# A change to a kernel

A Trainium2 kernel in Tile for eight cores. Each change is traced through the code before it is run; then its result is given, and at the end why.

## The inputs

From the reference program:

~~~python
D_MODEL = 1024
BATCH = 1
SEQ = 1024
DEPTH = 2
CHUNK = 64
N_A = max(1, DEPTH // 2)
N_B = DEPTH - N_A
GDN_HEADS = 8
GDN_HEAD_DIM = 128
GDN_WIDTH = GDN_HEADS * GDN_HEAD_DIM
CONV_WIDTH = 4
SB_HEADS = 16
SB_HEAD_DIM = 64
SB_WIDTH = SB_HEADS * SB_HEAD_DIM
Q_BLOCK = 128
EPS = 1e-6
kernel_name = "yoco_gdn_stickbreaking_trunk"
_drawn_inputs = setup_float32
def setup_float32(seed: int = 0) -> dict:
    key = jax.random.key(0)
    ks = jax.random.split(key, 24)
    D = D_MODEL
    nrm = lambda k, shape, s: jax.random.normal(k, shape, jnp.float32) * s
    dt = jnp.exp(jax.random.uniform(ks[8], (N_A, GDN_HEADS), minval=np.log(1e-3), maxval=np.log(1e-1)))
    return {
        "x": nrm(ks[0], (BATCH, SEQ, D), 1.0),
        "c": nrm(ks[1], (BATCH, D), 1.0),
        "norm_g": 1.0 + nrm(ks[2], (DEPTH, D), 0.02),
        "w_ada": nrm(ks[3], (DEPTH, D, 3 * D), 0.5 * D ** -0.5),
        "b_ada": nrm(ks[4], (DEPTH, 3 * D), 0.02),
        "w_in_a": nrm(ks[5], (N_A, D, 4 * GDN_WIDTH + 2 * GDN_HEADS), D ** -0.5),
        "conv_w_a": nrm(ks[6], (N_A, CONV_WIDTH, 3 * GDN_WIDTH), CONV_WIDTH ** -0.5),
        "a_log_a": jnp.log(jax.random.uniform(ks[7], (N_A, GDN_HEADS), minval=1.0, maxval=16.0)),
        "dt_bias_a": dt + jnp.log(-jnp.expm1(-dt)),
        "o_gain_a": 1.0 + nrm(ks[9], (N_A, GDN_HEAD_DIM), 0.02),
        "w_out_a": nrm(ks[10], (N_A, GDN_WIDTH, D), GDN_WIDTH ** -0.5),
        "kv_norm_g": 1.0 + nrm(ks[11], (D,), 0.02),
        "w_ada_kv": nrm(ks[12], (D, 2 * D), 0.5 * D ** -0.5),
        "b_ada_kv": nrm(ks[13], (2 * D,), 0.02),
        "w_kv": nrm(ks[14], (D, 2 * SB_WIDTH), D ** -0.5),
        "k_gain": 1.0 + nrm(ks[15], (SB_HEAD_DIM,), 0.02),
        "w_in_b": nrm(ks[16], (N_B, D, 2 * SB_WIDTH), D ** -0.5),
        "q_gain_b": 1.0 + nrm(ks[17], (N_B, SB_HEAD_DIM), 0.02),
        "w_out_b": nrm(ks[18], (N_B, SB_WIDTH, D), SB_WIDTH ** -0.5),
    }
def setup_float32(seed=0):
    import zlib
    import numpy as np
    out = dict(_drawn_inputs(seed))
    spreads = {}
    factors = {'norm_g': 7.725,
     'b_ada': 2.929,
     'o_gain_a': 8.0,
     'kv_norm_g': 8.0,
     'b_ada_kv': 8.0,
     'k_gain': 8.0,
     'q_gain_b': 8.0}
    for name, (base, spread) in spreads.items():
        noise = np.random.default_rng([zlib.crc32(name.encode()), seed]).standard_normal(out[name].shape)
        drawn = base * np.exp(spread * noise) if base else spread * noise
        out[name] = __import__('jax').numpy.asarray(drawn.astype(out[name].dtype))
    for name, factor in factors.items():
        out[name] = (out[name] * factor).astype(out[name].dtype)
    return out
def setup_inputs():
    return {k: jnp.asarray(v).astype(jnp.bfloat16) for k, v in setup_float32(0).items()}
~~~

## The kernel

This version passes the check below. Parts that the changes do not touch are left out, as marked.

~~~python
from concourse import mybir
import concourse.bass as bass
from concourse.libnrt import get_dma_mask_from_physical
from concourse.replica_groups import PhysicalAddress, logical_to_physical_core_id
ACT = mybir.ActivationFunctionType
OP = mybir.AluOpType
AX = mybir.AxisListType
ET_ = mybir.EngineType
BF = mybir.dt.bfloat16
HF = mybir.dt.float16
F32 = mybir.dt.float32
G8 = [list(range(8))]
AXES = ("core_a", "core_b", "hbm")
def input_shard_spec():
    return {
        "w_ada": (None, None, AXES),
        "w_ada_kv": (None, AXES),
        "a_log_a": (None, AXES),
        "dt_bias_a": (None, AXES),
    }
def kernel(tc, ins, outs):
    nc = tc.nc
    with tc.manual_schedule(engines={ET_.PE, ET_.SP}):
        body(tc, nc, ins, outs)
def phys_of(arm, rank):
    chip = arm.logical - arm.logical % 8
    return logical_to_physical_core_id(chip + rank, arm.node_id_4, trn_type="TRN2")
def to_root(arm, rank):
    return PhysicalAddress.from_phys(phys_of(arm, rank), node_id=arm.node_id_4)
def engines_of(arm, rank):
    return get_dma_mask_from_physical(int(arm) % 128, phys_of(arm, rank))
def arrivals(arm):
    here = phys_of(arm, 0)
    return sum(bin(get_dma_mask_from_physical(phys_of(arm, r), here)).count("1") for r in range(8))
def run_interleaved(main, fill, n=1):
    for _ in main:
        for _ in range(n):
            next(fill, None)
    for _ in fill:
        pass
def body(tc, nc, ins, outs):
    V, S, P, T, Y = nc.vector, nc.scalar, nc.gpsimd, nc.tensor, nc.sync
    out = outs[0]
    pools = {}
    def open_pool(name, **kw):
        cm = tc.sbuf_pool(name=name, **kw)
        pools[name] = cm
        return cm.__enter__()
    def close_pool(name):
        pools.pop(name).__exit__(None, None, None)
    sb = open_pool("sb", bufs=1)
    wk = open_pool("wk", bufs=2)
    pp_cm = tc.psum_pool(name="ps", bufs=8)
    pp = pp_cm.__enter__()
    pa = open_pool("pa", bufs=1)
    def bank(dt=F32, n=None):
        return pp.tile([128, n or (512 if dt == F32 else 1024)], dt, name="b", tag="b")
    def t_(shape, dt, name, tag=None, pool=None, at=None):
        if at is None:
            return (pool or sb).tile(shape, dt, name=name, tag=tag or name)
        return pa.tile(shape, dt, name=name, tag=tag or name, offset=at)
    def flat(ap):
        return ap.rearrange("p a b -> p (a b)")
    def after(ins_, dep, reason):
        tc.add_manual_dep(ins_.ins, dep.ins.name, mybir.DependencyInfo(mybir.DependencyClass.Sync, mybir.DependencyReason.DATA), reason=reason)
    O_X = 0
    O_H = O_X + 16384
    O_W = O_H + 16384
    O_A0 = O_W + 8256
    O_PRE = O_A0 + 6144
    O_ACT = O_PRE + 6336
    O_DG = O_ACT + 6144
    O_ET = O_DG + 3072
    O_M1 = O_ET + 4096
    O_STG = O_M1 + 10240
    O_G0 = O_STG + 6144
    O_TH = O_G0 + 2048
    x = ins["x"]
    def rows(ap):
        return ap.rearrange("(a b) -> a b", b=128)
    start = tc.manual_schedule(engines={ET_.PE, ET_.SP, ET_.Pool, ET_.DVE, ET_.Activation})
    start.__enter__()
    RC = t_([8, 128], BF, "RC", at=O_PRE + 4096)
    Y.dma_start(out=RC[:], in_=rows(ins["c"][0, :]))
    wada_src = ins["w_ada"].rearrange("l (k p) c -> p k l c", p=128)
    wada0 = t_([128, 8, 384], BF, "wada0", at=O_A0)
    Y.dma_start(out=wada0[:], in_=wada_src[:, :, 0, :])
    R0 = t_([32, 128], BF, "R0", at=O_PRE + 4352)
    Y.dma_start(out=R0[0:24, :], in_=rows(ins["b_ada"][0, :]))
    Y.dma_start(out=R0[24:32, :], in_=rows(ins["norm_g"][0, :]))
    pid = Y.partition_id()
    xown = t_([128, 1024], BF, "xown")
    Y.dma_start(out=xown[:], in_=x[0, bass.ds(pid * 128, 128), :])
    xt = [t_([128, 1024], BF, f"x{i}", at=O_X + 2048 * i) for i in range(8)]
    def load_x(i):
        return Y.dma_start(out=xt[i][:], in_=x[0, 128 * i : 128 * i + 128, :])
    for i in range(4):
        load_x(i)
    zer = t_([128, 512], BF, "zer", at=O_PRE + 2048 * 3)
    V.memset(zer[:], 0.0)
    def warm(n, w=512, src=None):
        wb = bank()
        z = zer if src is None else src
        for _ in range(n):
            T.matmul(wb[:, 0:w], lhsT=z[:, 0:128], rhs=z[:, 0:w], start=True, stop=True)
    mod0 = t_([128, 8, 4], F32, "mod0")
    cc0 = tc.collective(replica_groups=G8, shared_outs=[mod0[:]], sems=1)
    cc = cc0.__enter__()
    warm(6)
    idn = t_([128, 128], BF, "idn")
    P.memset(idn[:], 0.0)
    P.affine_select(out=idn[:], in_=idn[:], pattern=[[-1, 128]], compare_op=OP.not_equal, fill=1.0, base=0, channel_multiplier=1)
    idh = t_([128, 128], HF, "idh")
    V.tensor_copy(idh[:], idn[:])
    mhalf = t_([128, 16], F32, "mhalf")
    P.memset(mhalf[:], -0.5)
    ones = t_([128, 128], BF, "ones")
    P.memset(ones[:], 1.0)
    U = t_([128, 128], BF, "U")
    P.affine_select(out=U[:], in_=ones[:], pattern=[[1, 128]], compare_op=OP.is_ge, fill=0.0, base=0, channel_multiplier=-1)
    NU = t_([128, 128], BF, "NU")
    P.tensor_scalar(NU[:], U[:], -1.0, None, OP.mult)
    SU = t_([128, 128], HF, "SU")
    P.affine_select(out=SU[:], in_=ones[:], pattern=[[1, 128]], compare_op=OP.is_ge, fill=0.0, base=-1, channel_multiplier=-1)
    z1 = wk.tile([128, 128], BF, name="dgt", tag="dgt", bufs=4)
# ... lines 126 to 131 left out
    def make_mask(b_):
        m = wk.tile([128, 64], HF, name="mw", tag="mw")
        n2 = 64 // b_
        P.memset(m[:], 1.0)
        mv = m[:].rearrange("p (g j) -> p g j", j=b_)
        P.affine_select(out=mv, in_=mv, pattern=[[-2 * b_, n2], [0, b_]], compare_op=OP.is_ge, fill=0.0, base=-b_, channel_multiplier=1)
        P.affine_select(out=mv, in_=mv, pattern=[[2 * b_, n2], [0, b_]], compare_op=OP.is_ge, fill=0.0, base=2 * b_ - 1, channel_multiplier=-1)
        m4 = t_([128, 256], HF, f"mm{b_}")
        P.tensor_copy(m4[:].rearrange("p (a b) -> p a b", a=4), m[:].unsqueeze(1).to_broadcast([128, 4, 64]))
        masks[b_] = m4
    rc = bank(BF)
    T.transpose(rc[:, 0:8], RC[:], idn[0:8, 0:8])
    thc = t_([128, 8], F32, "thc")
    S.activation(thc[:], rc[:, 0:8], ACT.Tanh, scale=0.5)
    ca = t_([128, 8], HF, "ca")
    V.scalar_tensor_tensor(ca[:], thc[:], 1.0, rc[:, 0:8], OP.add, OP.mult)
    warm(8)
    mp = bank()
    for j in range(3):
        for k in range(8):
            T.matmul(mp[:, j : j + 1], lhsT=wada0[:, k, 128 * j : 128 * j + 128], rhs=ca[:, k : k + 1], start=(k == 0), stop=(k == 7))
    LV = (1, 2, 4, 8, 16, 32, 64)
    ev = t_([128, 7], F32, "ev")
    for l, b_ in enumerate(LV):
        V.reduce_sum(ev[:, l : l + 1], idn[:].rearrange("p (g h j) -> p g h j", h=2, j=b_)[:, :, 0, :], AX.XY)
    Ys = [t_([128, 4, 128], HF, f"Y{h}") for h in range(2)]
    for h in range(2):
        V.memset(Ys[h][:], 0.0)
    dt32 = t_([128, 2], F32, "dt32")
    xs = [t_([128, 1024], HF, f"xs{i}", at=O_STG + 2048 * i if i < 3 else O_M1 + 2048 * (i - 3)) for i in range(8)]
    def rsqrt_(o, i_, scale):
        n = i_.shape[1]
        P.tensor_scalar(o, i_, scale, 1e-6, OP.mult, OP.add)
        P.tensor_tensor(o, o, mhalf[:, 0:n], OP.pow)
    mod0s = t_([128, 4], F32, "mod0s")
    ssx = t_([128, 3], F32, "ssx")
    jx = [t_([128, 512], BF, f"jx{i}", at=O_PRE + 1024 * i) for i in range(2)]
    S.activation(jx[0][:], xown[:, 0:512], ACT.Square, accum_out=ssx[:, 0:1])
    V.scalar_tensor_tensor(jx[1][:], xown[:, 512:1024], 1.0, xown[:, 512:1024], OP.mult, OP.mult, accum_out=ssx[:, 1:2])
    rs_op = P.tensor_tensor(ssx[:, 2:3], ssx[:, 0:1], ssx[:, 1:2], OP.add)
    rsqrt_(mod0s[:, 3:4], ssx[:, 2:3], 1.0 / 1024)
    V.tensor_scalar(mod0s[:, 0:3], mp[:, 0:3], 0.5, None, OP.mult)
    (r,) = cc.sems
    cc.remote_dma_broadcast_einops(mod0[:], mod0s[:], remote_sem=r, repeat="R p f -> S p R f")
    cc.wait_inc(r, 16, acquire=[mod0[:]])
    cc0.__exit__(None, None, None)
    trig0 = cc.last_trigger
    def behind(d, dep=None):
        after(d, trig0 if dep is None else dep, "behind a send")
    for i in range(4, 8):
        behind(load_x(i), rs_op)
    wz = t_([128, 8, 130], BF, "wz", at=O_W)
    wq3 = [t_([128, 8, 128], BF, f"wq{q}", at=O_W + 2112 + 2048 * q) for q in range(3)]
    wina = ins["w_in_a"][0, :, :].rearrange("(k p) c -> p k c", p=128)
    RCW = t_([12, 128], BF, "RCW")
    cw = ins["conv_w_a"][0, :, :]
    for qi in (1, 0, 2):
        behind(Y.dma_start(out=RCW[4 * qi : 4 * qi + 4, :], in_=cw[:, bass.ds(pid * 128 + 1024 * qi, 128)]))
    dtf = t_([128, 2], BF, "sc2")
    behind(Y.dma_start(out=dtf[:, 0:1], in_=ins["a_log_a"][0:1, 0:1].to_broadcast([128, 1])))
    behind(Y.dma_start(out=dtf[:, 1:2], in_=ins["dt_bias_a"][0:1, 0:1].to_broadcast([128, 1])))
    for j in range(2):
        behind(Y.dma_start(out=wz[:, :, 128 + j : 129 + j], in_=wina[:, :, bass.ds(pid + 4096 + 8 * j, 1)]))
    behind(Y.dma_start(out=wz[:, :, 0:128], in_=wina[:, :, bass.ds(pid * 128 + 3072, 128)]))
    for q in (1, 0, 2):
        behind(Y.dma_start(out=wq3[q][:], in_=wina[:, :, bass.ds(pid * 128 + 1024 * q, 128)]))
    rp0 = bank(BF)
    T.transpose(rp0[:, 0:32], R0[:], idn[0:32, 0:32])
    RT0 = t_([128, 32], F32, "RT0")
    V.tensor_copy(RT0[:], rp0[:, 0:32])
    warm(4)
    rsx = mod0[:, :, 3]
    m0 = t_([128, 24], F32, "m0")
    sc0 = t_([128, 8], F32, "sc0")
    def scale_x(i, eng):
        if eng is S:
            S.activation(xs[i][:], xt[i][:], ACT.Copy, scale=mod0[:, i, 3:4])
            return
        eng.tensor_scalar(xs[i][:], xt[i][:], mod0[:, i, 3:4], None, OP.mult)
    for b_ in LV:
        make_mask(b_)
    scale_x(0, V)
    scale_x(1, S)
    scale_x(2, V)
    V.tensor_tensor(m0[:].rearrange("p (r j) -> p r j", j=3), mod0[:, :, 0:3], RT0[:, 0:24].rearrange("p (r j) -> p r j", j=3), OP.add)
    V.scalar_tensor_tensor(sc0[:], m0[:, 8:16], 1.0, RT0[:, 24:32], OP.add, OP.mult)
    scale_x(4, V)
    scale_x(3, S)
    hT = [[t_([128, 512], HF, f"hT{k}_{hh}", at=O_H + 8192 * hh + 1024 * k) for k in range(8)] for hh in range(2)]
    def trans_x(hh):
        bs = [bank(HF) for _ in range(4)]
        for i in range(4):
            for k in range(8):
                c0 = 512 * (k % 2) + 128 * i
                T.transpose(bs[k // 2][:, c0 : c0 + 128], xs[4 * hh + i][:, 128 * k : 128 * k + 128], idh[:])
            if hh == 0:
                warm(1)
        return bs
    def evac_x(hh, b, g, eng):
        for k in (2 * g, 2 * g + 1):
            src = b[:, 512 * (k % 2) : 512 * (k % 2) + 512]
            if eng is S:
                S.activation(hT[hh][k][:], src, ACT.Identity, scale=sc0[:, k : k + 1], bias=m0[:, k : k + 1])
            else:
                V.tensor_scalar(hT[hh][k][:], src, sc0[:, k : k + 1], m0[:, k : k + 1], OP.mult, OP.add)
    bx0 = trans_x(0)
    evac_x(0, bx0[0], 0, S)
# ... lines 239 to 247 left out
    RTC = t_([128, 12], F32, "RTC")
# ... lines 249 to 254 left out
    evac_x(1, bx1[1], 1, V)
    evac_x(1, bx1[2], 2, V)
    R = t_([64, 128], BF, "R")
    P.memset(R[:], 0.0)
    behind(Y.dma_start(out=R[0:24, :], in_=rows(ins["b_ada"][1, :])))
    behind(Y.dma_start(out=R[24:40, :], in_=rows(ins["b_ada_kv"])))
    behind(Y.dma_start(out=R[40:48, :], in_=rows(ins["norm_g"][1, :])))
    behind(Y.dma_start(out=R[48:56, :], in_=rows(ins["kv_norm_g"])))
    for j in range(2):
        behind(Y.dma_start(out=R[56:57, 64 * j : 64 * j + 64], in_=ins["k_gain"].rearrange("(o a) -> o a", o=1)))
        behind(Y.dma_start(out=R[57:58, 64 * j : 64 * j + 64], in_=ins["q_gain_b"][0:1, :]))
    behind(Y.dma_start(out=R[58:59, :], in_=ins["o_gain_a"][0:1, :]))
    wada1 = t_([128, 8, 384], BF, "wada1", at=O_M1)
    behind(Y.dma_start(out=wada1[:], in_=wada_src[:, :, 1, :]))
    wadk = t_([128, 8, 256], BF, "wadk", at=O_M1 + 6144)
    behind(Y.dma_start(out=wadk[:], in_=ins["w_ada_kv"].rearrange("(k p) c -> p k c", p=128)))
    dcv = [t_([128, 4, 128], HF, f"dcv{q}", at=O_DG + 1024 * q) for q in range(3)]
    def taps(q):
        for j in range(4):
            P.tensor_scalar(dcv[q][:, j, :], idn[:], RTC[:, 4 * q + j : 4 * q + j + 1], None, OP.mult)
    taps(1)
    gates = [t_([128, 1024], HF, "gate0", at=O_G0), t_([128, 1024], HF, "gate1", at=O_ET)]
    def gate_gen(gi, mm, eng):
        for hh in range(2):
            b = bank()
            for i in range(4):
                k = 4 * hh + i
                dgt = wk.tile([128, 128], HF, name="dgt", tag="dgt", bufs=4)
                eng.tensor_scalar(dgt[:], idn[:], mm[:, 16 + k : 17 + k], None, OP.mult)
                T.matmul(b[:, 128 * i : 128 * i + 128], lhsT=ones[:], rhs=dgt[:], start=True, stop=True)
            S.copy(gates[gi][:, 512 * hh : 512 * hh + 512], b[:])
            yield
    Xs, XTs = [], []
    for h in range(2):
        for nm, l in (("X", Xs), ("XT", XTs)):
            t = t_([128, 4, 128], HF, f"{nm}s{h}", at=O_X + 12288 + 2048 * (nm == "X") + 1024 * h)
            V.tensor_copy(t[:], idh[:].unsqueeze(1).to_broadcast([128, 4, 128]))
            l.append(t)
    pre = [[t_([128, 515], HF, f"pre{qi}_{hh}", at=O_PRE + 1056 * (3 * hh + qi)) for qi in range(3)] for hh in range(2)]
    act = [[t_([128, 512], HF, f"act{qi}_{hh}", at=O_ACT + 1024 * (3 * hh + qi)) for qi in range(3)] for hh in range(2)]
    for q in range(3):
        V.memset(pre[0][q][:, 0:3], 0.0)
    zs = t_([128, 8, 128], HF, "zs", at=O_A0 + 4096)
    zab = t_([128, 8, 2], F32, "zab")
    zbanks = {}
    def th_tile(n=512):
        return wk.tile([128, n], F32, name="th", tag="th")
    def zab_proj(hh):
        for i2 in range(2):
            b = bank()
            for i in range(2):
                c0 = 128 * (2 * i2 + i)
                for k in range(8):
                    T.matmul(b[:, 130 * i : 130 * i + 130], lhsT=hT[hh][k][:, c0 : c0 + 128], rhs=wz[:, k, :], start=(k == 0), stop=(k == 7))
            b3 = b[:, 0:260].rearrange("p (a c) -> p a c", c=130)
            t0 = 4 * hh + 2 * i2
            V.tensor_copy(zab[:, t0 : t0 + 2, :], b3[:, :, 128:130])
            zbanks[t0] = b3
    def zsilu(t0):
        b3 = zbanks.pop(t0)[:, :, 0:128]
        th = th_tile(256)
        t3 = th[:].rearrange("p (a c) -> p a c", a=2)
        S.activation(t3, b3, ACT.Tanh, scale=0.5)
        V.scalar_tensor_tensor(zs[:, t0 : t0 + 2, :], t3, 1.0, b3, OP.add, OP.mult)
    def proj(hh, qi, eng):
        b = bank()
        for k in range(8):
            T.matmul(b[:], lhsT=wq3[qi][:, k, :], rhs=hT[hh][k][:], start=(k == 0), stop=(k == 7))
            if k % 2 == 1:
                yield
        (S.copy if eng is S else V.tensor_copy)(pre[hh][qi][:, 3:515], b[:])
        if hh == 0:
            P.tensor_copy(pre[1][qi][:, 0:3], pre[0][qi][:, 512:515])
    def conv(hh, qi):
        b = bank()
        for j in range(4):
            T.matmul(b[:], lhsT=dcv[qi][:, j, :], rhs=pre[hh][qi][:, j : j + 512], start=(j == 0), stop=(j == 3))
            if j % 2 == 1:
                yield
        th = th_tile()
        S.activation(th[:], b[:], ACT.Tanh, scale=0.5)
        yield
        V.scalar_tensor_tensor(act[hh][qi][:], th[:], 1.0, b[:], OP.add, OP.mult)
    def run(g):
        for _ in g:
            pass
# ... lines 341 to 347 left out
    zab_proj(1)
    S.activation(ya[:], zab[:, :, 1], ACT.Softplus, bias=dt32[:, 1:2])
    ghi = t_([128, 8], BF, "ghi")
    V.tensor_scalar(ghi[:], ya[:], ea[:, 0:1], None, OP.mult)
    glo = t_([128, 8], BF, "glo")
    V.scalar_tensor_tensor(glo[:], ya[:], ea[:, 0:1], ghi[:], OP.mult, OP.subtract)
    S.activation(beta[:], zab[:, :, 0], ACT.Tanh, scale=0.5)
    P.tensor_scalar(beta[:], beta[:], 0.5, 0.5, OP.mult, OP.add)
    k1 = proj(1, 1, V)
    run(k1)
    k0c = conv(0, 1)
    run(k0c)
    b = bank()
    T.matmul(b[:, 0:8], lhsT=U[:], rhs=ghi[:], start=True, stop=False)
    T.matmul(b[:, 0:8], lhsT=U[:], rhs=glo[:], start=False, stop=True)
    T.matmul(b[:, 8:16], lhsT=ones[:], rhs=ghi[:], start=True, stop=False)
    T.matmul(b[:, 8:16], lhsT=ones[:], rhs=glo[:], start=False, stop=True)
    eg2 = t_([128, 16], F32, "eg2")
    S.activation(eg2[:], b[:, 0:16], ACT.Exp, scale=-1.0)
    eg, egl = eg2[:, 0:8], eg2[:, 8:16]
    gc = t_([128, 8], F32, "gc")
# ... lines 369 to 372 left out
    ET = [t_([128, 4, 128], HF, f"ET{h}", at=O_ET + 1024 * h) for h in range(2)]
    ETs = [t_([128, 4, 128], HF, f"ETs{h}", at=O_ET + 2048 + 1024 * h) for h in range(2)]
    def decay(h):
        b = bank()
        for i in range(4):
            n = 4 * h + i
            o = b[:, 128 * i : 128 * i + 128]
            hi, lo = ghi[:, n : n + 1].to_broadcast([128, 128]), glo[:, n : n + 1].to_broadcast([128, 128])
            T.matmul(o, lhsT=hi, rhs=U[:], start=True, stop=False)
            T.matmul(o, lhsT=lo, rhs=U[:], start=False, stop=False)
            T.matmul(o, lhsT=NU[:], rhs=hi, start=False, stop=False)
            T.matmul(o, lhsT=NU[:], rhs=lo, start=False, stop=False)
            T.matmul(o, lhsT=idn[:], rhs=mpos[:], start=False, stop=True)
        S.activation(flat(ET[h][:]), b[:], ACT.Exp, scale=-1.0)
        V.tensor_tensor(ETs[h][:], ET[h][:], SU[:].unsqueeze(1).to_broadcast([128, 4, 128]), OP.mult)
    decay(0)
    next(gg, None)
# ... lines 390 to 402 left out
    HT = {}
# ... lines 404 to 406 left out
    for j, nm in enumerate(("u", "wn", "MT", "QT", "og")):
        HT[nm] = [t_([128, 4, 128], HF, f"{nm}{h}", at=O_H + 2048 * j + 1024 * h) for h in range(2)]
    Sb = [t_([128, 128], HF, f"Sb{n}", at=O_A0 + 2048 + 256 * n) for n in range(8)]
    ogT = t_([128, 8, 128], HF, "ogT", at=O_PRE)
# ... lines 411 to 413 left out
    RT = t_([128, 64], F32, "RT")
    def bc(ap, n=4):
        return ap.unsqueeze(2).to_broadcast([128, n, 128])
    def v4(b):
        return b[:, 0:512].rearrange("p (a b) -> p a b", a=4)
    def sumsq(h, qi, eng):
        a_ = act[h][qi]
        sq = wk.tile([128, 512], HF, name="sq", tag="sq")
        eng.tensor_tensor(sq[:], a_[:], a_[:], OP.mult)
        b = bank(n=8)
        for i in range(4):
            T.matmul(b[:, i : i + 1], lhsT=sq[:, 128 * i : 128 * i + 128], rhs=ones[:, 0:1], start=True, stop=True)
        o = 8 * (qi == 0) + 4 * h
        V.tensor_scalar(ss[:, o : o + 4], b[:, 0:4], 4e-6, None, OP.add)
# ... lines 428 to 444 left out
    def trans4(a_):
        b = bank(HF, n=512)
        for i in range(4):
            T.transpose(b[:, 128 * i : 128 * i + 128], a_[:, 128 * i : 128 * i + 128], idh[:])
        return v4(b)
    def scale4(dst, src, sc, h):
        for i in range(4):
            S.activation(dst[:, i, :], src[:, i, :], ACT.Copy, scale=sc[:, 4 * h + i : 4 * h + i + 1])
    def prep_k(h):
        c4 = slice(4 * h, 4 * h + 4)
        bk = trans4(act[h][1])
        yield
        scale4(HT["ke"][h], bk, eg, h)
        V.tensor_tensor(HT["kdec"][h][:], bk, bc(kd[:, c4]), OP.mult)
        for i in range(4):
            P.tensor_scalar(HT["dM"][h][:, i, :], idh[:], egl[:, 4 * h + i : 4 * h + i + 1], None, OP.mult)
        yield
    def prep_v(h):
        c4 = slice(4 * h, 4 * h + 4)
        bv = trans4(act[h][2])
        yield
        V.tensor_tensor(HT["vb"][h][:], bv, bc(ik[:, c4]), OP.mult)
# ... lines 467 to 481 left out
    def cols(t, lb, par):
        return t.rearrange("p a (g h j) -> p (a g) h j", h=2, j=lb)[:, :, par, :]
    def cols1(t, lb, par):
        return t.rearrange("p (g h j) -> p g h j", h=2, j=lb)[:, :, par, :]
    def solve_level(h, l):
        lb = LV[l]
        NT, X, XT = HT["NT"][h], Xs[h], XTs[h]
# ... lines 489 to 508 left out
    def post(h):
        c4 = slice(4 * h, 4 * h + 4)
        XT = XTs[h]
# ... lines 512 to 536 left out
    def out_block(n):
        h, i = n // 4, n % 4
        attT, u, QT = (HT[nm][h] for nm in ("attT", "u", "QT"))
        ob = bank(n=128)
        T.matmul(ob[:], lhsT=attT[:, i, :], rhs=u[:, i, :], start=True, stop=(n == 0))
        if n > 0:
            T.matmul(ob[:], lhsT=QT[:, i, :], rhs=Sb[n][:], start=False, stop=True)
        j = wk.tile([128, 128], BF, name="jo", tag="jo")
        S.activation(j[:], ob[:], ACT.Square, scale=(4.0 / 128) ** 0.5, accum_out=so[:, n : n + 1])
        obs[n] = ob
    def out_scale(n):
        c2 = slice(n - 1, n + 1)
        P.tensor_tensor(fr[:, c2], so[:, c2], e2[:, c2], OP.add)
        P.tensor_tensor(fr[:, c2], fr[:, c2], mhalf[:, 0:2], OP.pow)
    def out_gate(n):
        for m in (n - 1, n):
            V.scalar_tensor_tensor(HT["og"][m // 4][:, m % 4, :], obs.pop(m)[:], fr[:, m : m + 1], zs[:, m, :], OP.mult, OP.mult)
    def out_trans(n):
        tb = bank(HF, n=256)
        for j, m in enumerate((n - 1, n)):
            T.transpose(tb[:, 128 * j : 128 * j + 128], HT["og"][m // 4][:, m % 4, :], idh[:])
        S.activation(flat(ogT[:, n - 1 : n + 1, :]), tb[:], ACT.Copy, scale=RT[:, 58:59])
# ... lines 559 to 579 left out
    def params_T():
        rp1 = bank(BF)
        T.transpose(rp1[:, 0:64], R[:], idn[0:64, 0:64])
        V.tensor_copy(RT[:], rp1[:, 0:64])
        yield
    mp1 = []
    def mod1_gen():
# ... lines 587 to 595 left out
        mod1 = t_([128, 8, 8], F32, "mod1")
        with tc.collective(replica_groups=G8, shared_outs=[mod1[:]], sems=1) as cc:
            (r,) = cc.sems
            cc.remote_dma_broadcast_einops(mod1[:], mod1s[:], remote_sem=r, repeat="R p f -> S p R f")
            cc.wait_inc(r, 16, acquire=[mod1[:]])
        mp1.extend([mod1])
        yield
    def mod1_use():
        mod1 = mp1[0]
        m1 = t_([128, 24], F32, "m1")
        P.tensor_tensor(m1[:].rearrange("p (r j) -> p r j", j=3), mod1[:, :, 0:3], RT[:, 0:24].rearrange("p (r j) -> p r j", j=3), OP.add)
        mk = t_([128, 16], F32, "mk")
        P.tensor_tensor(mk[:].rearrange("p (r j) -> p r j", j=2), mod1[:, :, 3:5], RT[:, 24:40].rearrange("p (r j) -> p r j", j=2), OP.add)
        sc1 = t_([128, 8], F32, "sc1")
        P.tensor_scalar(sc1[:], m1[:, 8:16], 1.0, None, OP.add)
        P.tensor_tensor(sc1[:], sc1[:], RT[:, 40:48], OP.mult)
        sck = t_([128, 8], F32, "sck")
        P.tensor_scalar(sck[:], mk[:, 8:16], 1.0, None, OP.add)
        P.tensor_tensor(sck[:], sck[:], RT[:, 48:56], OP.mult)
        kqg = t_([128, 1], F32, "kqg")
        P.tensor_scalar(kqg[:], RT[:, 56:57], 0.125, None, OP.mult)
        P.tensor_tensor(kqg[:], kqg[:], RT[:, 57:58], OP.mult)
        return m1, mk, sc1, sck, kqg
    woap = t_([128, 8, 1024], HF, "woap")
    wkv = t_([128, 8, 2048], BF, "wkv")
    winb = t_([128, 8, 2048], BF, "winb")
    def bulk_loads():
        big = [(wkv, ins["w_kv"][:, :], j) for j in (0, 1)] + [(winb, ins["w_in_b"][0, :, :], j) for j in (0, 1)]
        big += [(wkv, ins["w_kv"][:, :], j) for j in (2, 3)] + [(winb, ins["w_in_b"][0, :, :], j) for j in (2, 3)]
        for k in range(8):
            wst = t_([128, 1024], BF, f"woa{k}", at=O_STG + 2048 * (k % 3))
            behind(Y.dma_start(out=wst[:], in_=ins["w_out_a"][0, 128 * k : 128 * k + 128, :]))
            (V if k % 3 == 2 else P).tensor_tensor(woap[:, k, :], wst[:], gates[0][:], OP.mult)
            if k >= 2:
                load_big(*big.pop(0))
            yield
        for w in big:
            load_big(*w)
    def load_big(w, src, j):
        for k in range(0, 8, 2):
            behind(Y.dma_start(out=w[:, k : k + 2, 512 * j : 512 * j + 512], in_=src.rearrange("(k p) c -> p k c", p=128)[:, k : k + 2, 512 * j : 512 * j + 512]))
    decay(1)
    gram(0)
    gram(1)
    def solver(h):
        for l in range(7):
            yield from solve_level(h, l)
    def fill_v():
        yield from proj(0, 2, S)
        yield from proj(1, 2, S)
        yield from conv(0, 2)
        yield from conv(1, 2)
        yield from prep_v(0)
        yield from prep_v(1)
        yield from params_T()
        yield from mod1_gen()
    def fill_q():
        yield from prep_k(0)
        yield from proj(0, 0, S)
        yield from prep_k(1)
        yield from proj(1, 0, S)
        yield from conv(0, 0)
        yield from conv(1, 0)
        yield from prep_q(0)
        yield from prep_q(1)
    def z_gen():
        zsilu(4)
        yield
        zsilu(6)
        yield
    def both(*gens):
        gens = list(gens)
        while gens:
            for g_ in list(gens):
                try:
                    next(g_)
                except StopIteration:
                    gens.remove(g_)
                    continue
                yield
# ... lines 676 to 683 left out
                next(f, None)
        if st_ % 2 == 0:
            next(bl, None)
    run(sv[0])
    run(sv[1])
    run(f)
    run(bl)
    run(post(0))
    run(post(1))
    run(scan())
    ogA = t_([128, 8, 128], HF, "ogA", at=O_PRE + 2048)
    def a2a(dst, src):
        with tc.collective(replica_groups=G8, shared_outs=[dst[:]], sems=1) as cc:
            (r,) = cc.sems
            cc.remote_dma_broadcast_einops(dst[:], src[:], remote_sem=r, rearrange="R p S f -> S p R f")
            cc.wait_inc(r, 16, acquire=[dst[:]])
        return cc.last_trigger
    trig1 = a2a(ogA, ogT)
    m1, mk, sc1, sck, kqg = mod1_use()
    run(gate_gen(1, m1, V))
    wobp = t_([128, 8, 1024], HF, "wobp")
    wobs = []
    for k in range(8):
        wst = t_([128, 1024], BF, f"wob{k}", at=O_H + 2048 * k)
        behind(Y.dma_start(out=wst[:], in_=ins["w_out_b"][0, 128 * k : 128 * k + 128, :]), trig1)
        wobs.append(wst)
    warm(4, src=xown)
    x1 = t_([128, 1024], F32, "x1")
    ss1 = t_([128, 2], F32, "ss1")
    yb = []
    for hh in range(2):
        sl = slice(512 * hh, 512 * hh + 512)
        b = bank()
        T.matmul(b[:], lhsT=idn[:], rhs=xown[:, sl], start=True, stop=False)
        for k in range(8):
            T.matmul(b[:], lhsT=ogA[:, k, :], rhs=woap[:, k, sl], start=False, stop=(k == 7))
        j = wk.tile([128, 512], BF, name="j5", tag="th")
        S.activation(j[:], b[:], ACT.Square, accum_out=ss1[:, hh : hh + 1])
        yb.append(b)
    rs1 = t_([128, 1], F32, "rs1")
    V.tensor_add(rs1[:], ss1[:, 0:1], ss1[:, 1:2])
    rsqrt_(rs1[:], rs1[:], 1.0 / 1024)
    xn = t_([128, 1024], HF, "xn", at=O_PRE + 4096)
    V.tensor_scalar(xn[:, 0:512], yb[0][:], rs1[:, 0:1], None, OP.mult)
    S.activation(xn[:, 512:1024], yb[1][:], ACT.Copy, scale=rs1[:, 0:1])
    V.tensor_copy(x1[:, 0:512], yb[0][:])
    S.copy(x1[:, 512:1024], yb[1][:])
    bA, bB = bank(HF), bank(HF)
    for b in (bA, bB):
        for k in range(8):
            T.transpose(b[:, 128 * k : 128 * k + 128], xn[:, 128 * k : 128 * k + 128], idh[:])
    hk = [t_([128, 128], HF, f"hk{k}") for k in range(8)]
    hq = [t_([128, 128], HF, f"hq{k}") for k in range(8)]
    for k in range(8):
        V.tensor_scalar(hk[k][:], bA[:, 128 * k : 128 * k + 128], sck[:, k : k + 1], mk[:, k : k + 1], OP.mult, OP.add)
        S.activation(hq[k][:], bB[:, 128 * k : 128 * k + 128], ACT.Identity, scale=sc1[:, k : k + 1], bias=m1[:, k : k + 1])
    start.__exit__(None, None, None)
    for k in range(8):
        V.tensor_tensor(wobp[:, k, :], wobs[k][:], gates[1][:], OP.mult)
    close_pool("pa")
    pb = open_pool("pb", bufs=1, reuse_waits="tile")
    st = {n: t_([128, 8, 128], HF, n, pool=pb) for n in ("kTs", "qTs", "vs", "zTs", "kTa", "qTa", "va", "zTa", "o2", "oA")}
    kTs, qTs, vs, zTs, kTa, qTa, va, zTa, o2, oA = st.values()
    def proj1(h, w, c0):
        b = bank()
        for k in range(8):
            T.matmul(b[:], lhsT=h[k][:], rhs=w[:, k, c0 : c0 + 512], start=(k == 0), stop=(k == 7))
        return b
    def head_norm(b):
        b3 = b[:].rearrange("p (a d) -> p a d", d=64)
        s2 = pb.tile([128, 8, 64], F32, name="s2", tag="s2", bufs=2)
        S.activation(s2[:], b3, ACT.Square)
        ssh = wk.tile([128, 8], F32, name="ssh", tag="ssh")
        V.reduce_sum(ssh[:], s2[:], AX.X)
        rsh = wk.tile([128, 8], F32, name="rsh", tag="rsh")
        rsqrt_(rsh[:], ssh[:], 1.0 / 64)
        nb = pb.tile([128, 512], HF, name="nb", tag="nb", bufs=4)
        V.tensor_tensor(nb[:].rearrange("p (a d) -> p a d", d=64), b3, rsh[:].unsqueeze(2).to_broadcast([128, 8, 64]), OP.mult)
        return nb
    def to_T(nb, dst, hh, scale):
        tb = bank(HF, n=512)
        for i in range(4):
            T.transpose(tb[:, 128 * i : 128 * i + 128], nb[:, 128 * i : 128 * i + 128], idh[:])
        o = flat(dst[:, 4 * hh : 4 * hh + 4, :])
        if scale is None:
            S.copy(o, tb[:])
        else:
            S.activation(o, tb[:], ACT.Copy, scale=scale)
    nk0 = head_norm(proj1(hk, wkv, 0))
    nk1 = head_norm(proj1(hk, wkv, 512))
    nq0 = head_norm(proj1(hq, winb, 0))
    nq1 = head_norm(proj1(hq, winb, 512))
    to_T(nk0, kTs, 0, kqg[:, 0:1])
    to_T(nk1, kTs, 1, kqg[:, 0:1])
    a2a(kTa, kTs)
    bv0 = proj1(hk, wkv, 1024)
    to_T(nq0, qTs, 0, None)
    bv1 = proj1(hk, wkv, 1536)
    to_T(nq1, qTs, 1, None)
    a2a(qTa, qTs)
    S.copy(flat(vs[:, 0:4, :]), bv0[:])
    V.tensor_copy(flat(vs[:, 4:8, :]), bv1[:])
    a2a(va, vs)
    zz = []
    for hh in range(2):
        b = proj1(hq, winb, 1024 + 512 * hh)
        sg = pb.tile([128, 512], F32, name="sg", tag="sg", bufs=2)
        S.activation(sg[:], b[:], ACT.Sigmoid)
        z_ = pb.tile([128, 512], HF, name="zz", tag="zz", bufs=2)
        V.tensor_tensor(z_[:], b[:], sg[:], OP.mult)
        zz.append(z_)
    for hh in range(2):
        to_T(zz[hh], zTs, hh, None)
    a2a(zTa, zTs)
    kflat = flat(kTa[:])
    def att_logits(i, h):
        n = 128 * (i + 1)
        hp = slice(64 * h, 64 * h + 64)
        keep = pb.tile([128, 1024], F32, name="keep", tag="keep", bufs=3)
        for c0 in range(0, n, 512):
            cw_ = min(512, n - c0)
            b = bank()
            T.matmul(b[:, 0:cw_], lhsT=qTa[hp, i, :], rhs=kflat[hp, c0 : c0 + cw_], start=True, stop=(c0 + cw_ < n))
            if c0 + cw_ == n:
                T.matmul(b[:, cw_ - 128 : cw_], lhsT=idn[:], rhs=mkeep[:], start=False, stop=True)
            S.activation(keep[:, c0 : c0 + cw_], b[:, 0:cw_], ACT.Sigmoid, scale=-1.0)
        A = pb.tile([128, 1040], F32, name="A", tag="A", bufs=3)
        P.memset(A[:, n : n + 1], 1.0)
        kr = keep[:, 0:n][:, ::-1]
        V.tensor_tensor_scan(A[:, 0:n][:, ::-1], kr, kr, 1.0, OP.mult, OP.bypass)
        w = pb.tile([128, 1024], HF, name="w", tag="w", bufs=3)
        P.tensor_tensor(w[:, 0:n], A[:, 1 : n + 1], A[:, 0:n], OP.subtract)
        return w
    def att_trans(i, h, w):
        n = 128 * (i + 1)
        tb = bank(HF)
        for s in range(i + 1):
            T.transpose(tb[:, 128 * s : 128 * s + 128], w[:, 128 * s : 128 * s + 128], idh[:])
        wT = pb.tile([128, 1024], HF, name="wT", tag="wT", bufs=3)
        S.copy(wT[:, 0:n], tb[:, 0:n])
        return wT
    oTs = {}
    def att_out(i, h, wT):
        hp = slice(64 * h, 64 * h + 64)
        if h == 0:
            oTs[i] = bank(n=128)
        oT = oTs[i]
        for s in range(i + 1):
            T.matmul(oT[hp, :], lhsT=va[:, s, hp], rhs=wT[:, 128 * s : 128 * s + 128], start=(s == 0), stop=(s == i))
        if h == 1:
            V.tensor_tensor(o2[:, i, :], oT[:], zTa[:, i, :], OP.mult)
    units = [(i, h) for i in range(7, -1, -1) for h in range(2)]
    ws, wts = {}, {}
    for step in range(len(units) + 4):
        if step < len(units):
            ws[step] = att_logits(*units[step])
        if 0 <= step - 2 < len(units):
            wts[step - 2] = att_trans(*units[step - 2], ws.pop(step - 2))
        if 0 <= step - 3 < len(units):
            att_out(*units[step - 3], wts.pop(step - 3))
    a2a(oA, o2)
    xo = t_([128, 1024], BF, "xo", pool=pb)
    xall = t_([128, 8, 1024], BF, "xall", tag="wkv")
    for hh in range(2):
        sl = slice(512 * hh, 512 * hh + 512)
        b = bank()
        for k in range(8):
            T.matmul(b[:], lhsT=oA[:, k, :], rhs=wobp[:, k, sl], start=(k == 0), stop=(k == 7))
        V.tensor_tensor(xo[:, sl], b[:], x1[:, sl], OP.add)
    with tc.collective(replica_groups=G8, shared_outs=[xall[:]], sems=2) as cc:
        for arm in tc.SwitchCoreId([ET_.Pool], n=512):
            me = arm.logical % 8
            root = to_root(arm, 0)
            for hh in range(2):
                sl = slice(512 * hh, 512 * hh + 512)
                cc.remote_dma(xall[:, me, sl], xo[:, sl], remote_sem=cc.sems[hh], pid=root.pnc, routing_id=root.rid, dma_engine_mask=engines_of(arm, 0))
            if me == 0:
                for hh in range(2):
                    cc.wait_inc(cc.sems[hh], arrivals(arm), acquire=[xall[:, :, 512 * hh : 512 * hh + 512]])
    with tc.If(pid == 0):
        for hh in range(2):
            sl = slice(512 * hh, 512 * hh + 512)
            for i in range(0, 8, 2):
                rows2 = out[0, 128 * i : 128 * i + 256, sl].rearrange("(a p) c -> p a c", p=128)
                Y.dma_start(out=rows2, in_=xall[:, i : i + 2, sl])
    close_pool("pb")
    pp_cm.__exit__(None, None, None)
    close_pool("wk")
    close_pool("sb")
~~~

## The check

Each version is built for the chip and then run in the instruction-level simulator with its race detector on. The run must end, and the outputs must be finite and agree with the reference within bounds. A version can fail by a data race, a semaphore race, a deadlock, NaN or inf, wrong values, a read of memory that it has not written, or a refusal by the build. The simulator fills memory that was never written with NaN and refuses most reads of bytes that still belong to an earlier tile. Tile gives a tile its slot at its first write; tiles of one tag take their slots in the order in which the code first writes them, while other ready work may be reordered; a deadlock over slots is found when the kernel is built. The race detector takes semaphore waits and drains, with what follows from them, as order. Queue order serves between TensorE's matmuls and transposes, except in the row-tile case below; on another engine it does not order a compute instruction's write after an earlier compute instruction's read, whatever the distance. It also counts as data races, when nothing orders them, two engines on one PSUM bank and 32-partition quadrant, reads included; two matmuls from different row tiles of one tiling mode into one bank and quadrant; and two Pool instructions in which different Q7 cores both read or both write the same 16 partitions, the cores being counted from each operand's start partition. A wait on an engine's compute instruction covers its earlier compute instructions. Most reads of SBUF or PSUM bytes last written under another tensor's name are refused, padding included.

## Change 1, to the kernel above

~~~diff
--- before.py
+++ after.py
@@ -20,7 +20,7 @@
     }
 def kernel(tc, ins, outs):
     nc = tc.nc
-    with tc.manual_schedule(engines={ET_.PE, ET_.SP}):
+    with tc.manual_schedule(engines={ET_.PE, ET_.SP, ET_.Pool, ET_.DVE, ET_.Activation}):
         body(tc, nc, ins, outs)
 def phys_of(arm, rank):
     chip = arm.logical - arm.logical % 8
@@ -78,8 +78,6 @@
     x = ins["x"]
     def rows(ap):
         return ap.rearrange("(a b) -> a b", b=128)
-    start = tc.manual_schedule(engines={ET_.PE, ET_.SP, ET_.Pool, ET_.DVE, ET_.Activation})
-    start.__enter__()
     RC = t_([8, 128], BF, "RC", at=O_PRE + 4096)
     Y.dma_start(out=RC[:], in_=rows(ins["c"][0, :]))
     wada_src = ins["w_ada"].rearrange("l (k p) c -> p k l c", p=128)
@@ -273,7 +271,7 @@
         for j in range(4):
             P.tensor_scalar(dcv[q][:, j, :], idn[:], RTC[:, 4 * q + j : 4 * q + j + 1], None, OP.mult)
     taps(1)
-    gates = [t_([128, 1024], HF, "gate0", at=O_G0), t_([128, 1024], HF, "gate1", at=O_ET)]
+    gates = [t_([128, 1024], HF, "gate0", at=O_G0), t_([128, 1024], HF, "gate1")]
     def gate_gen(gi, mm, eng):
         for hh in range(2):
             b = bank()
@@ -702,13 +700,22 @@
     m1, mk, sc1, sck, kqg = mod1_use()
     run(gate_gen(1, m1, V))
     wobp = t_([128, 8, 1024], HF, "wobp")
-    wobs = []
     for k in range(8):
-        wst = t_([128, 1024], BF, f"wob{k}", at=O_H + 2048 * k)
-        behind(Y.dma_start(out=wst[:], in_=ins["w_out_b"][0, 128 * k : 128 * k + 128, :]), trig1)
-        wobs.append(wst)
-    warm(4, src=xown)
+        behind(Y.dma_start(out=wobp[:, k, :].bitcast(BF), in_=ins["w_out_b"][0, 128 * k : 128 * k + 128, :]), trig1)
+    eps = t_([128, 1], F32, "eps")
+    V.memset(eps[:], 1e-6)
+    hb2 = t_([128, 2], BF, "hb2")
+    V.memset(hb2[:], 0.0)
+    V.memset(hb2[0:64, 0:1], 1.0)
+    V.memset(hb2[64:128, 1:2], 1.0)
+    tiny = t_([128, 1], F32, "tiny")
+    S.activation(tiny[:], eps[:], ACT.Sqrt)
+    warm(10, src=xown)
+    def rsqrt_act(o, i_, scale):
+        S.activation(o, i_, ACT.Sqrt, scale=scale, bias=eps[:, 0:1])
+        V.reciprocal(o, o)
     x1 = t_([128, 1024], F32, "x1")
+    x1h = t_([128, 1024], HF, "xn", at=O_PRE + 4096)
     ss1 = t_([128, 2], F32, "ss1")
     yb = []
     for hh in range(2):
@@ -719,83 +726,109 @@
             T.matmul(b[:], lhsT=ogA[:, k, :], rhs=woap[:, k, sl], start=False, stop=(k == 7))
         j = wk.tile([128, 512], BF, name="j5", tag="th")
         S.activation(j[:], b[:], ACT.Square, accum_out=ss1[:, hh : hh + 1])
+        V.tensor_copy(x1h[:, sl], b[:])
+        if hh == 0:
+            S.copy(x1[:, sl], b[:])
         yb.append(b)
     rs1 = t_([128, 1], F32, "rs1")
     V.tensor_add(rs1[:], ss1[:, 0:1], ss1[:, 1:2])
-    rsqrt_(rs1[:], rs1[:], 1.0 / 1024)
-    xn = t_([128, 1024], HF, "xn", at=O_PRE + 4096)
-    V.tensor_scalar(xn[:, 0:512], yb[0][:], rs1[:, 0:1], None, OP.mult)
-    S.activation(xn[:, 512:1024], yb[1][:], ACT.Copy, scale=rs1[:, 0:1])
-    V.tensor_copy(x1[:, 0:512], yb[0][:])
-    S.copy(x1[:, 512:1024], yb[1][:])
-    bA, bB = bank(HF), bank(HF)
-    for b in (bA, bB):
-        for k in range(8):
-            T.transpose(b[:, 128 * k : 128 * k + 128], xn[:, 128 * k : 128 * k + 128], idh[:])
-    hk = [t_([128, 128], HF, f"hk{k}") for k in range(8)]
+    rsqrt_act(rs1[:], rs1[:], 1.0 / 1024)
+    dg1 = t_([128, 128], HF, "dg1")
+    V.tensor_scalar(dg1[:], idh[:], rs1[:, 0:1], None, OP.mult)
+    warm(4, src=xown)
+    xb = [bank(), bank()]
+    for k in range(8):
+        T.matmul(xb[k // 4][:, 128 * (k % 4) : 128 * (k % 4) + 128], lhsT=x1h[:, 128 * k : 128 * k + 128], rhs=dg1[:], start=True, stop=True)
+    hk = [t_([128, 128], HF, f"hk{k}", tag=f"mm{LV[k]}" if k < 7 else "Y0") for k in range(8)]
     hq = [t_([128, 128], HF, f"hq{k}") for k in range(8)]
-    for k in range(8):
-        V.tensor_scalar(hk[k][:], bA[:, 128 * k : 128 * k + 128], sck[:, k : k + 1], mk[:, k : k + 1], OP.mult, OP.add)
-        S.activation(hq[k][:], bB[:, 128 * k : 128 * k + 128], ACT.Identity, scale=sc1[:, k : k + 1], bias=m1[:, k : k + 1])
-    start.__exit__(None, None, None)
-    for k in range(8):
-        V.tensor_tensor(wobp[:, k, :], wobs[k][:], gates[1][:], OP.mult)
+    def modulate(o, k, sc, sh, eng):
+        src = xb[k // 4][:, 128 * (k % 4) : 128 * (k % 4) + 128]
+        if eng is S:
+            S.activation(o[:], src, ACT.Identity, scale=sc[:, k : k + 1], bias=sh[:, k : k + 1])
+        else:
+            V.tensor_scalar(o[:], src, sc[:, k : k + 1], sh[:, k : k + 1], OP.mult, OP.add)
+    for k in (0, 4, 1, 5, 2, 6, 3, 7):
+        modulate(hk[k], k, sck, mk, V if k < 4 else S)
+    for k in (0, 4, 1, 5, 2, 6, 3, 7):
+        modulate(hq[k], k, sc1, m1, V if k < 4 else S)
+    V.tensor_copy(x1[:, 512:1024], yb[1][:])
     close_pool("pa")
     pb = open_pool("pb", bufs=1, reuse_waits="tile")
-    st = {n: t_([128, 8, 128], HF, n, pool=pb) for n in ("kTs", "qTs", "vs", "zTs", "kTa", "qTa", "va", "zTa", "o2", "oA")}
-    kTs, qTs, vs, zTs, kTa, qTa, va, zTa, o2, oA = st.values()
-    def proj1(h, w, c0):
+    kTs, kTa, vs, va, zTs, zTa, o2, oA = (t_([128, 8, 128], HF, n, pool=pb) for n in ("kTs", "kTa", "vs", "va", "zTs", "zTa", "o2", "oA"))
+    qTs, qTa = (t_([128, 8, 130], HF, n, pool=pb) for n in ("qTs", "qTa"))
+    nk = [t_([128, 512], HF, f"nk{h}", pool=pb) for h in range(2)]
+    rqn = t_([128, 8, 2], F32, "rqn", pool=pb)
+    ccq = tc.collective(replica_groups=G8, shared_outs=[kTa[:], qTa[:], va[:], zTa[:]], sems=4)
+    cc = ccq.__enter__()
+    def send(j, dst, src):
+        cc.remote_dma_broadcast_einops(dst[:], src[:], remote_sem=cc.sems[j], rearrange="R p S f -> S p R f")
+        cc.wait_inc(cc.sems[j], 16, acquire=[dst[:]])
+    def proj_t(h, w, c0):
         b = bank()
         for k in range(8):
             T.matmul(b[:], lhsT=h[k][:], rhs=w[:, k, c0 : c0 + 512], start=(k == 0), stop=(k == 7))
         return b
-    def head_norm(b):
+    def proj_f(h, w, c0):
+        b = bank()
+        for i in range(4):
+            for k in range(8):
+                T.matmul(b[:, 128 * i : 128 * i + 128], lhsT=w[:, k, c0 + 128 * i : c0 + 128 * i + 128], rhs=h[k][:], start=(k == 0), stop=(k == 7))
+        return b
+    def norm_k(b, hh):
         b3 = b[:].rearrange("p (a d) -> p a d", d=64)
         s2 = pb.tile([128, 8, 64], F32, name="s2", tag="s2", bufs=2)
         S.activation(s2[:], b3, ACT.Square)
-        ssh = wk.tile([128, 8], F32, name="ssh", tag="ssh")
-        V.reduce_sum(ssh[:], s2[:], AX.X)
         rsh = wk.tile([128, 8], F32, name="rsh", tag="rsh")
-        rsqrt_(rsh[:], ssh[:], 1.0 / 64)
-        nb = pb.tile([128, 512], HF, name="nb", tag="nb", bufs=4)
-        V.tensor_tensor(nb[:].rearrange("p (a d) -> p a d", d=64), b3, rsh[:].unsqueeze(2).to_broadcast([128, 8, 64]), OP.mult)
-        return nb
-    def to_T(nb, dst, hh, scale):
+        V.reduce_sum(rsh[:], s2[:], AX.X)
+        rsqrt_act(rsh[:], rsh[:], 1.0 / 64)
+        V.tensor_tensor(nk[hh][:].rearrange("p (a d) -> p a d", d=64), b3, rsh[:].unsqueeze(2).to_broadcast([128, 8, 64]), OP.mult)
+    def trans_k(hh):
         tb = bank(HF, n=512)
         for i in range(4):
-            T.transpose(tb[:, 128 * i : 128 * i + 128], nb[:, 128 * i : 128 * i + 128], idh[:])
-        o = flat(dst[:, 4 * hh : 4 * hh + 4, :])
-        if scale is None:
-            S.copy(o, tb[:])
-        else:
-            S.activation(o, tb[:], ACT.Copy, scale=scale)
-    nk0 = head_norm(proj1(hk, wkv, 0))
-    nk1 = head_norm(proj1(hk, wkv, 512))
-    nq0 = head_norm(proj1(hq, winb, 0))
-    nq1 = head_norm(proj1(hq, winb, 512))
-    to_T(nk0, kTs, 0, kqg[:, 0:1])
-    to_T(nk1, kTs, 1, kqg[:, 0:1])
-    a2a(kTa, kTs)
-    bv0 = proj1(hk, wkv, 1024)
-    to_T(nq0, qTs, 0, None)
-    bv1 = proj1(hk, wkv, 1536)
-    to_T(nq1, qTs, 1, None)
-    a2a(qTa, qTs)
+            T.transpose(tb[:, 128 * i : 128 * i + 128], nk[hh][:, 128 * i : 128 * i + 128], idh[:])
+        S.activation(flat(kTs[:, 4 * hh : 4 * hh + 4, :]), tb[:], ACT.Copy, scale=kqg[:, 0:1])
+    sqs = [pb.tile([128, 512], BF, name="sqq", tag="sqq", bufs=2) for _ in range(2)]
+    rqb = bank(n=16)
+    def square_q(b, hh):
+        S.activation(sqs[hh][:], b[:], ACT.Square)
+        V.tensor_copy(qTs[:, 4 * hh : 4 * hh + 4, 0:128], b[:].rearrange("p (a t) -> p a t", t=128))
+    def sum_q(hh):
+        for i in range(4):
+            j = 4 * hh + i
+            T.matmul(rqb[:, 2 * j : 2 * j + 2], lhsT=sqs[hh][:, 128 * i : 128 * i + 128], rhs=hb2[:], start=True, stop=True)
+    bk0 = proj_t(hk, wkv, 0)
+    norm_k(bk0, 0)
+    bk1 = proj_t(hk, wkv, 512)
+    norm_k(bk1, 1)
+    bq0 = proj_f(hq, winb, 0)
+    square_q(bq0, 0)
+    trans_k(0)
+    bq1 = proj_f(hq, winb, 512)
+    trans_k(1)
+    send(0, kTa, kTs)
+    square_q(bq1, 1)
+    sum_q(0)
+    bv0 = proj_t(hk, wkv, 1024)
+    sum_q(1)
+    rq = wk.tile([128, 16], F32, name="rq", tag="rq")
+    S.activation(rq[:], rqb[:], ACT.Sqrt, scale=1.0 / 64, bias=eps[:, 0:1])
+    S.activation(tiny[:], eps[:], ACT.Sigmoid)
+    V.reciprocal(rq[:], rq[:])
+    V.tensor_copy(qTs[:, :, 128:130], rq[:].rearrange("p (a h) -> p a h", h=2))
+    send(1, qTa, qTs)
     S.copy(flat(vs[:, 0:4, :]), bv0[:])
-    V.tensor_copy(flat(vs[:, 4:8, :]), bv1[:])
-    a2a(va, vs)
-    zz = []
-    for hh in range(2):
-        b = proj1(hq, winb, 1024 + 512 * hh)
+    bv1 = proj_t(hk, wkv, 1536)
+    S.copy(flat(vs[:, 4:8, :]), bv1[:])
+    send(2, va, vs)
+    def proj_z(hh):
+        b = proj_f(hq, winb, 1024 + 512 * hh)
         sg = pb.tile([128, 512], F32, name="sg", tag="sg", bufs=2)
         S.activation(sg[:], b[:], ACT.Sigmoid)
-        z_ = pb.tile([128, 512], HF, name="zz", tag="zz", bufs=2)
-        V.tensor_tensor(z_[:], b[:], sg[:], OP.mult)
-        zz.append(z_)
-    for hh in range(2):
-        to_T(zz[hh], zTs, hh, None)
-    a2a(zTa, zTs)
+        V.tensor_tensor(flat(zTs[:, 4 * hh : 4 * hh + 4, :]), b[:], sg[:], OP.mult)
+    for k in range(8):
+        V.tensor_tensor(wobp[:, k, :], wobp[:, k, :].bitcast(BF), gates[1][:], OP.mult)
     kflat = flat(kTa[:])
+    V.tensor_scalar(rqn[:], qTa[:, :, 128:130], -1.0, None, OP.mult)
     def att_logits(i, h):
         n = 128 * (i + 1)
         hp = slice(64 * h, 64 * h + 64)
@@ -803,10 +836,11 @@
         for c0 in range(0, n, 512):
             cw_ = min(512, n - c0)
             b = bank()
-            T.matmul(b[:, 0:cw_], lhsT=qTa[hp, i, :], rhs=kflat[hp, c0 : c0 + cw_], start=True, stop=(c0 + cw_ < n))
-            if c0 + cw_ == n:
+            last = c0 + cw_ == n
+            T.matmul(b[:, 0:cw_], lhsT=qTa[hp, i, 0:128], rhs=kflat[hp, c0 : c0 + cw_], start=True, stop=not last)
+            if last:
                 T.matmul(b[:, cw_ - 128 : cw_], lhsT=idn[:], rhs=mkeep[:], start=False, stop=True)
-            S.activation(keep[:, c0 : c0 + cw_], b[:, 0:cw_], ACT.Sigmoid, scale=-1.0)
+            S.activation(keep[:, c0 : c0 + cw_], b[:, 0:cw_], ACT.Sigmoid, scale=rqn[:, i, h : h + 1])
         A = pb.tile([128, 1040], F32, name="A", tag="A", bufs=3)
         P.memset(A[:, n : n + 1], 1.0)
         kr = keep[:, 0:n][:, ::-1]
@@ -832,9 +866,14 @@
             T.matmul(oT[hp, :], lhsT=va[:, s, hp], rhs=wT[:, 128 * s : 128 * s + 128], start=(s == 0), stop=(s == i))
         if h == 1:
             V.tensor_tensor(o2[:, i, :], oT[:], zTa[:, i, :], OP.mult)
-    units = [(i, h) for i in range(7, -1, -1) for h in range(2)]
+    units = [(i, h) for i in (0, 7, 6, 5, 4, 3, 2, 1) for h in range(2)]
     ws, wts = {}, {}
     for step in range(len(units) + 4):
+        if step == 2:
+            proj_z(0)
+            proj_z(1)
+            send(3, zTa, zTs)
+            ccq.__exit__(None, None, None)
         if step < len(units):
             ws[step] = att_logits(*units[step])
         if 0 <= step - 2 < len(units):
~~~

### Trace

1. The hunks in order.
 - `kernel`: Pool, DVE and Activation join the outer manual schedule, and the inner `start` goes (enter here, exit later).
 - `gate1` moves from `O_ET` in `pa` to its own tag in `sb`, 2048 bytes.
 - `wobs` is gone; the DMA writes `wobp[:, k, :].bitcast(BF)`. New are `eps`, `hb2`, `tiny`, `rsqrt_act` and `warm(10)`.
 - `x1h` takes name and offset of `xn`; `dg1`, banks `xb`; `hk` on tags `mm1`..`mm64` and `Y0`; `modulate`.
 - `pb`: `qTs`/`qTa` are 130 wide; `nk`, `rqn`, `sqq` are new; one collective with four semaphores; `proj_t`, `proj_f`, `rqb`, `rq`.
 - `att_logits`: scale is `rqn[:, i, h : h + 1]`. Units start with i=0; at step 2 come `proj_z`, `send(3)` and the exit.

2. Schedule. Is every `start` reference gone? Both the `__enter__` and the `__exit__` are deleted, and all five engines now follow the code's order to the end. A cycle would need an instruction waiting on one that the code places later. Data waits point backwards, so only slots could do that; steps 6 and 9 count them.

3. `gate1`. Its late reader is `V.tensor_tensor(wobp[:, k, :], wobp[:, k, :].bitcast(BF), gates[1][:], OP.mult)`, after `close_pool("pa")`. With the old offset, `pb` tiles could have covered it; in `sb` it stays. Writer: `S.copy(gates[gi][:, ...], b[:])` for hh=0 and 1, all 1024 columns. The in-place multiply has 2-byte input and output at equal addresses, element for element, and `tensor_tensor` has no two-port mode that splits halves. All eight DMAs fill columns 0..1023 of each k under the tensor's own name, and Tile orders each multiply behind its DMA.

4. Space. `sb` gains `gate1` 2048, `dg1` 256 and three small tiles of 32, and loses eight `hk` of 256 = 2048, since these reuse slots of 512 (`mm`) and 1024 (`Y0`). In `wk`, `rq` adds 128 and `ssh` frees 64. Net growth is about 416 bytes. The total cannot be formed, as lines are left out. `pb`: 8×2048 + 2×2080 + 2048 + 64 + s2 4096 + sqq 2048 + sg 4096 + keep 12288 + A 12480 + w 6144 + wT 6144 + xo 2048 = 72000. Before: 20480 + 4096 + 4096 + 4096 + 2048 + 12288 + 12480 + 12288 + 2048 = 73920. So `pb` shrinks, below the 85248 of `pa`.

5. Normalisation of x1. `x1h` is written by V from both `yb` banks; S squares the same bank. Could S and V collide in a bank? Tile serialises two engines in one bank of one tile. `x1h` lies at `O_PRE + 4096`, right after `ogA` (2048 from `O_PRE + 2048`), so PE's reading of `ogA` is not overwritten. `dg1` is diag(rs1). The matmul gives out[f, t] = x1[t, f]·rs1[t], the transposed xn. Bank k//4, columns 128·(k%4): k=0 is bank 0 column 0, k=4 bank 1 column 0, k=7 bank 1 column 384. Each is a closed group, so `start=True` does no harm to finished columns. In `modulate` V reads `xb[0]` and S `xb[1]`: different banks. `x1[:, 0:512]` comes from S in the loop and the other half from V at the end, before `yb[1]` is released.

6. `hk` tags. For k=0..6 `LV[k]` gives 1..64, and k=7 uses `Y0`. The earlier holders are masks and `Ys[0]`, whose printed users end with the solver; `solve_level` and `post` are partly left out but precede this code. Each `hk` is written whole before PE reads it. Bank count here: `yb[1]`, `xb` ×2, then bk0, bk1, bq0, tb, bq1. `xb` is drained before bk0 can start, because bk0 reads all eight `hk`; rqb, bv0 and bv1 come later, with bk0, bk1 and bq0 done. At most about six are live. `rqb` takes its slot at the first `sum_q`.

7. k and q. `proj_t` gives [token, feature] and `norm_k` norms per 64 columns as before. `proj_f` gives [feature, token]; its four groups run one after another in disjoint columns. `square_q` writes `qTs[:, 4*hh : 4*hh+4, 0:128]`. `sum_q`: lhsT [128 features, 128 tokens], rhs `hb2` [128, 2], so output is tokens by two heads at columns 2j, 2j+1. j=0 writes 0:2, j=4 8:10, j=7 14:16, so all 16 columns read by the Sqrt are written. `hb2` is zeroed and its halves set to 1 from partitions 0 and 64. `rq` goes to columns 128:130, so all 130 columns are written before `send(1)`. Received `qTa[t, R, 128+h]` holds token t of source R, matching query block i = R on output partitions. `rqn[:, i, h : h + 1]` is [128, 1] F32, a legal scale operand.

8. The mask. `mkeep` is added in PSUM and then multiplied by rq, where before the logits were already normalised. Does the mask survive? q has an rms near ten (norm gain about 7.7), so rq is near 0.1. A mask of thousands still saturates Sigmoid; one of a few tens would not. Its value sits in left-out lines, so this stays a doubt. The factor 0.125 and both gains remain in `kqg` on k, and the product is otherwise the same as before.

9. Collective. `send(j)` broadcasts and waits 16 on `cc.sems[j]`, one semaphore per transfer, so no two transfers fill one count. Each core sends j before waiting on j, in the same order on all cores; every source is produced by earlier code. Can the early reads of `kTa` and `qTa`, before `__exit__`, be unordered? Each has `acquire=[dst[:]]` on its wait, ahead of its readers. What the builder makes of reads before the exit is not printed. `zTs` is filled by `proj_z(0)` and `proj_z(1)` as [feature, token] with b·sigmoid(b), replacing the transposes; `send(3)` follows and `zTa` is first read in `att_out` at step 4, after the exit at step 2.

10. Attention slots. Step 0 makes w0, step 1 w1, step 2 w2, then `att_trans` uses w0: three live of `bufs=3`. Step 3 makes w3 after w0 is popped and read. The last steps only drain. wT: at most two live of three. `keep` and `A` are consumed within the step. Units (0,0),(0,1) have n=128: memset at A column 128, scan over 0:128, subtract reads 1:129; all written. Then (7,0) has n=1024, column 1024 of 1040. `oTs[0]` opens at step 3 and closes at step 4.

11. ScalarE and legality. The Trainium skill's ScalarE page warns that a function absent from the active set returns garbage, but a compiler pass places loads before each; Sqrt to Sigmoid is therefore only a cost. `rsqrt_act` writes in place with F32, S then V across engines under Tile's tracking. Bias `eps` is written before. Pool gets no PSUM operand. Vector multiplies with `b` take one PSUM input only.

12. Weighing. No printed line yields a certain fault. The riskiest points are the reads inside the open collective, closed as to order by `cc.wait_inc(cc.sems[j], 16, acquire=[dst[:]])`, and the mask scaled by rq, which rests on a value not shown. The forecast is a pass, with wrong values as the main alternative.

Verdict before the run: it passes the check (chance of passing: 77 in 100).

### Result

The version passed the check.

## Why change 1 passed

A near version deadlocked:

~~~text
concourse.bass_interp.DeadlockException: Deadlock detected!
Core 0, ins I-1719, BassTilePoolBoundary (release boundary of pool pa) from kernel.py::50 deadlocked waiting for instruction I-1895, InstTensorTensor from kernel.py::832 to complete in instruction I-1719
Core 0, ins I-1719, BassTilePoolBoundary (release boundary of pool pa) from kernel.py::50 deadlocked waiting for instruction I-1897, InstTensorTensor from kernel.py::832 to complete in instruction I-1719
Core 0, ins I-1719, BassTilePoolBoundary (release boundary of pool p
~~~

From that version to this one:

~~~diff
--- before.py
+++ after.py
@@ -272,5 +272,5 @@
             P.tensor_scalar(dcv[q][:, j, :], idn[:], RTC[:, 4 * q + j : 4 * q + j + 1], None, OP.mult)
     taps(1)
-    gates = [t_([128, 1024], HF, "gate0", at=O_G0), t_([128, 1024], HF, "gate1", at=O_ET)]
+    gates = [t_([128, 1024], HF, "gate0", at=O_G0), t_([128, 1024], HF, "gate1")]
     def gate_gen(gi, mm, eng):
         for hh in range(2):
@@ -701,9 +701,6 @@
     run(gate_gen(1, m1, V))
     wobp = t_([128, 8, 1024], HF, "wobp")
-    wobs = []
     for k in range(8):
-        wst = t_([128, 1024], BF, f"wob{k}", at=O_H + 2048 * k)
-        behind(Y.dma_start(out=wst[:], in_=ins["w_out_b"][0, 128 * k : 128 * k + 128, :]), trig1)
-        wobs.append(wst)
+        behind(Y.dma_start(out=wobp[:, k, :].bitcast(BF), in_=ins["w_out_b"][0, 128 * k : 128 * k + 128, :]), trig1)
     eps = t_([128, 1], F32, "eps")
     V.memset(eps[:], 1e-6)
@@ -743,5 +740,5 @@
     for k in range(8):
         T.matmul(xb[k // 4][:, 128 * (k % 4) : 128 * (k % 4) + 128], lhsT=x1h[:, 128 * k : 128 * k + 128], rhs=dg1[:], start=True, stop=True)
-    hk = [t_([128, 128], HF, f"hk{k}") for k in range(8)]
+    hk = [t_([128, 128], HF, f"hk{k}", tag=f"mm{LV[k]}" if k < 7 else "Y0") for k in range(8)]
     hq = [t_([128, 128], HF, f"hq{k}") for k in range(8)]
     def modulate(o, k, sc, sh, eng):
@@ -830,5 +827,5 @@
         V.tensor_tensor(flat(zTs[:, 4 * hh : 4 * hh + 4, :]), b[:], sg[:], OP.mult)
     for k in range(8):
-        V.tensor_tensor(wobp[:, k, :], wobs[k][:], gates[1][:], OP.mult)
+        V.tensor_tensor(wobp[:, k, :], wobp[:, k, :].bitcast(BF), gates[1][:], OP.mult)
     kflat = flat(kTa[:])
     V.tensor_scalar(rqn[:], qTa[:, :, 128:130], -1.0, None, OP.mult)
~~~

The easiest place to break was the `wobp` multiply, which the change moves from before `close_pool("pa")` to after `proj_z` is defined.

In the near version it read `wobs[k]` (at `O_H`) and `gates[1]` (at `O_ET`), both tiles of `pa`. The message has the release boundary of `pa` waiting for I-1895 and I-1897, `InstTensorTensor` from the line `V.tensor_tensor(wobp[:, k, :], wobs[k][:], gates[1][:], OP.mult)`. What the message shows: a pool's release boundary waits even for accesses to its tiles that are coded after the close.

DVE now follows code order. In front of the multiplies stand DVE writes of `pb` tiles, such as `nk` in `norm_k` and `qTs` in `square_q`. They likely wait for that boundary; the printed message cuts off before this half.

The passing version no longer has this late reader of `pa`: `gate1` has its own slot in `sb`, and the DMA fills `wobp[:, k, :].bitcast(BF)`, multiplied in place. In the original kernel the multiplies stood before `close_pool("pa")`. The new `hk` tags give back eight slots of 256 bytes, exactly the 2048 of `gate1`; they likely serve space only.

On a chip. No chip run of this version is shown, and a pass in the simulator leaves that open.

The trace in hindsight. Step 3 decided it: `gate1` and the weights are no longer in `pa`. Its reason is false: "With the old offset, `pb` tiles could have covered it"; the boundary waits for that reader, and the near version deadlocked.

Step 2 is false in "so only slots could do that": the release of `pa` is a further wait on later code. Its "steps 6 and 9 count them" is also wrong; step 9 counts no slots, step 10 does.

The sums of step 4 recount to 72000, 73920 and 416. The result settles the mask doubt of step 8, whose rms near ten was an estimate and whose mask value is left out, and the doubt of step 9 about reads before `__exit__`. Step 6 leaned on the partly unseen `solve_level` and `post`. It is also false in "`xb` is drained before bk0 can start": the `hq` calls of `modulate` read `xb` too, and bk0 waits only for `hk`; bq0 is the first projection that needs `hq`. The eight banks still sufficed. In step 9 the wait is only declared: `cc.wait_inc` executes nothing there, and it is the later readers of `dst` that wait for the count of 16, whether they stand before or after the exit.

To carry over. When a manual schedule is widened to an engine and one of its instructions moves past a pool's close, check whether that instruction still touches the closed pool's tiles while earlier work on the same engine writes the pool that reuses the space.
